# A change to a kernel

A Trainium2 kernel in raw Bass. Each change is traced through the code before it is run; then its result is given, and at the end why.

## The inputs

From the reference program:

~~~python
D_MODEL = 1024
BATCH = 1
SEQ = 256
DEPTH = 2
N_HEADS = 8
N_KV_HEADS = 2
HEAD_DIM = 64
ATTN_WIDTH = N_HEADS * HEAD_DIM
KV_WIDTH = N_KV_HEADS * HEAD_DIM
WINDOW = 128
ROT_DIM = HEAD_DIM // 4
ROPE_THETA = 500000.0
HGRN_HEADS = 4
HGRN_HEAD_DIM = 128
HGRN_WIDTH = HGRN_HEADS * HGRN_HEAD_DIM
CHUNK = 64
NORM_EPS = 1e-6
MASK_VALUE = -1e30
SPLITS = (ATTN_WIDTH, KV_WIDTH, KV_WIDTH, ATTN_WIDTH,
          HGRN_WIDTH, HGRN_WIDTH, HGRN_WIDTH, HGRN_WIDTH,
          D_MODEL, D_MODEL)
IN_WIDTH = 2 * ATTN_WIDTH + 2 * KV_WIDTH + 4 * HGRN_WIDTH + 2 * D_MODEL
N_MIXERS = 2
N_A = (DEPTH + 1) // 2
N_B = DEPTH // 2
A_HEADS = 16
A_QK_DIM = 64
A_V_DIM = 64
A_KV_RANK = 256
IDX_HEADS = 8
IDX_DIM = 64
TOPK_MAX = 256
A_SPLITS = [A_HEADS * A_QK_DIM,
            A_HEADS * A_QK_DIM + A_KV_RANK,
            A_HEADS * A_QK_DIM + A_KV_RANK + IDX_HEADS * IDX_DIM,
            A_HEADS * A_QK_DIM + A_KV_RANK + IDX_HEADS * IDX_DIM + IDX_DIM]
B_HEADS = 8
def setup_inputs(seed=0):
    out = dict(first_inputs(seed))
    for name, value in second_inputs(seed + 1).items():
        if name != "x":
            out[name + "_2"] = value
    return out
def setup_inputs(seed=0):
    import zlib
    import numpy as np
    out = dict(_drawn_inputs(seed))
    spreads = {}
    factors = {'norm_w': 3.656,
     'attn_sinks': 8.0,
     'hgrn_norm_w': 5.477,
     'lb_logits': 8.0,
     'ada_b_2': 3.616,
     'a_kv_norm_2': 8.0,
     'b_subln_2': 8.0}
    for name, (base, spread) in spreads.items():
        noise = np.random.default_rng([zlib.crc32(name.encode()), seed]).standard_normal(out[name].shape)
        drawn = base * np.exp(spread * noise) if base else spread * noise
        out[name] = __import__('jax').numpy.asarray(drawn.astype(out[name].dtype))
    for name, factor in factors.items():
        out[name] = (out[name] * factor).astype(out[name].dtype)
    return out
~~~

## The kernel

This version passes the check below. Parts that the changes do not touch are left out, as marked.

~~~python
from contextlib import ExitStack
import numpy as np
import concourse.bass as bass
from concourse import mybir
ALU = mybir.AluOpType
ACT = mybir.ActivationFunctionType
AX = mybir.AxisListType
F32 = mybir.dt.float32
F32R = mybir.dt.float32r
I32 = mybir.dt.int32
P = 128
T = 256
NT = T // P
# ... lines 14 to 16 left out
HALF = 512
# ... lines 18 to 24 left out
RING = 4
PARTS = 3
# ... lines 27 to 29 left out
QUAD = 4
# ... lines 31 to 38 left out
ADA_ROWS = 32
ADA_GROUPS = [(layer, g) for layer in range(2) for g in range(3)]
ADA_COLS = {0: ((0, 0, 0.0), (1, 2, 1.0)), 1: ((2, 2, 0.0),), 2: ((3, 0, 1.0),)}
ADA_GATE = {1: (0, 0), 2: (1, 2)}
# ... lines 43 to 53 left out
def build_program(nc, I, out):
    with ExitStack() as ctx:
        def sb(name, shape, dt=F32):
            return ctx.enter_context(nc.sbuf_tensor(name, shape, dt))
        sems = {}
        def S(name):
            if name not in sems:
                sems[name] = ctx.enter_context(nc.semaphore(name))
            return sems[name]
        lin_ps = ctx.enter_context(nc.psum_tensor("lin_ps", [P, 4, HALF], F32))
        tmp_ps = ctx.enter_context(nc.psum_tensor("tmp_ps", [P, 4, HALF], F32))
        ring = sb("ring", [P, RING, 4, HALF])
        x = sb("x", [P, NT, D])
        whi = sb("whi", [P, PARTS, 2, HALF], F32R)
        wlo = sb("wlo", [P, PARTS, 2, HALF], F32R)
        hThi = sb("hThi", [P, KT, T], F32R)
        hTlo = sb("hTlo", [P, KT, T], F32R)
        hbhi = sb("hbhi", [P, 2, QUAD, T], F32R)
# ... lines 72 to 85 left out
        invf = sb("invf", [P, ROPE_HALF])
        ang = sb("ang", [P, NT, 2, ROPE_HALF])
        angk = sb("angk", [P, NT, 2, ROPE_HALF])
# ... lines 89 to 94 stand in the diff
        modc = sb("modc", [P, 2, 4, KT])
        gmod = sb("gmod", [P, 2, D])
        relT = sb("relT", [NBUCKET + 1, 16])
        lnp = sb("lnp", [P, 2, D])
        st = sb("st", [P, 3, 2, 8])
        bns = sb("bns", [P, NT, 2, 6])
        mv = sb("mv", [P, NT, 2])
# ... lines 102 to 109 left out
        def at(k, *shape):
            n = int(np.prod(shape))
            v = arena[:, int(k * 1024):int(k * 1024) + n]
            names = " ".join(f"d{j}" for j in range(len(shape)))
            return v if len(shape) == 1 else v.rearrange(
                f"p ({names}) -> p {names}", **{f"d{j}": s for j, s in enumerate(shape)})
# ... lines 116 to 147 left out
        hidden = [at(6, QUAD, T), at(7, QUAD, T)]
        osq = at(6, NT, D)
        iwk, ckv = hs[:, :, T:2 * T], hs[:, :, 2 * T:3 * T]
        done = {}
        turn_tmp, turn_lin = {}, {}
        units, halves, halves_at = [], [], {}
        visits = []
        count = {}
        def bump(name, n=1):
            count[name] = count.get(name, 0) + n
            return count[name]
        def read_of(name):
            if name in turn_tmp:
                n = turn_tmp[name]
                return S(f"tmp_read{n % 2}"), n // 2 + 1
            half, n = turn_lin[name]
            return S(f"lin_read{half}"), n + 1
        def win(w, c0, n, k0=0):
            return w[k0 * P:(k0 + 4) * P, c0:c0 + n].rearrange("(k p) n -> p k n", p=P)
        hT = (hThi, hTlo)
        block = ctx.enter_context(nc.Block())
        @block.tensor
        def _(pe):
            pending = [0]
            lin_last, lin_turns = [1], [0, 0]
            def unit(parts, split):
                n = len(units)
                landed = 16 * len(parts) + (units[n - RING]["landed"] if n >= RING else 0)
                units.append({"parts": parts, "landed": landed})
                if split is None:
                    pending[0] += 1
                else:
                    units[n]["release"] = (S("low_formed"), len(halves) + 2)
                    halves.extend((n, h, split) for h in range(2))
                return n
            def take(*parts):
                n = unit(parts, None)
                pe.wait_ge(S(f"w_landed{n % RING}"), units[n]["landed"])
                return ring[:, n % RING]
            def used(ins):
                n, pending[0] = pending[0], 0
                ins.then_inc(S("w_used"), n)
                value = bump("w_used", n)
                for u in units:
                    if "release" not in u:
                        u["release"] = (S("w_used"), value)
                return S("w_used"), value
            def take_halves(width, *parts):
                first = len(halves)
                unit(parts, width)
                for h in range(2):
                    pe.wait_ge(S("low_formed"), first + h + 1)
                    slot = (first + h) % PARTS
                    yield 2 * h, whi[:, slot], wlo[:, slot]
# ... lines 202 to 206 left out
            def finished(name, event):
                done[name] = event
                halves_at[name] = count.get("half_used", 0), count.get("w_used", 0)
            def wait_read(*names):
                for name in names:
                    pe.wait_ge(*read_of(name))
# ... lines 213 to 228 left out
            def open_lin(name, half=None):
                half = 1 - lin_last[0] if half is None else half
# ... lines 231 to 234 left out
                if n:
                    pe.wait_ge(S(f"lin_read{half}"), n)
# ... lines 237 to 290 left out
            def ada_close():
# ... lines 292 to 301 left out
                if g in ADA_GATE:
                    ps = open_tmp(f"adaG{n}")
                    for h in range(2):
                        row = ADA_ROWS * (ADA_GATE[g][1] + h)
                        mm = pe.matmul(ps[:, h, :], ones[row:row + 1, :], adaacc[row:row + 1, :], start=True, stop=True)
                    close_tmp(mm, f"adaG{n}")
            def ada(n):
# ... lines 309 to 312 left out
                for s in range(n):
# ... lines 314 to 321 left out
                    event = used(mm)
                finished(name, event)
            def attention(name, quads, q, k, v, vw, per, ocols, bufs, fills=None, lag=1, half=None):
# ... lines 325 to 338 left out
                def product(n):
# ... lines 340 to 355 left out
                    event = (S("att_pv"), bump("att_pv"))
                    finished(f"{name}o{i}", event)
                    finished(f"{name}pv{n}", event)
                half = 1 - lin_last[0] if half is None else half
# ... lines 360 to 378 left out
            for L in range(2):
# ... lines 380 to 428 left out
                attention(f"f{L}a", quads_a,
# ... lines 430 to 435 left out
                          half=turn_lin[f"f{L}ho"][0])
# ... lines 437 to 581 left out
        def full_tmp_of(eng, name):
            eng.wait_ge(*done[name])
            n = turn_tmp[name]
            return tmp_ps[:, 2 * (n % 2):2 * (n % 2) + 2, :]
        def full_lin_of(eng, name):
            eng.wait_ge(*done[name])
            half = turn_lin[name][0]
            return lin_ps[:, 2 * half:2 * half + 2, :]
        def read(ins, name):
            ins.then_inc(read_of(name)[0], 1)
        def flat(v):
            return v.rearrange("p a b -> p (a b)")
        @block.sync
        def _(sp):
            for n, unit in enumerate(units):
                if n >= RING:
                    sp.wait_ge(*units[n - RING]["release"])
                slot = ring[:, n % RING]
                for cols, src in unit["parts"]:
                    if isinstance(src, str):
# ... lines 602 to 604 left out
                        sp.dma_start(dst, I["a_w_uv_2"][0, :, r * P:(r + 1) * P, :].rearrange(
                            "h p d -> p h d")).then_inc(S(f"w_landed{n % RING}"), 16)
                    elif src.shape[1] == KT:
                        sp.dma_start(slot.rearrange("p a b -> p (a b)").rearrange("p (k r) -> p k r", k=KT),
                                     src).then_inc(S(f"w_landed{n % RING}"), 16)
                    else:
                        sp.dma_start(slot[:, :, cols], src).then_inc(S(f"w_landed{n % RING}"), 16)
            sp.wait_ge(S("affine"), 4)
            sp.dma_start(out.rearrange("b (i p) d -> p (b i) d", p=P), x[:]).then_inc(S("out_written"), 16)
            sp.wait_ge(S("out_written"), 16)
        @block.gpsimd
        def _(pool):
# ... lines 617 to 622 stand in the diff
            pool.memset(ones[:], 1.0).then_inc(S("ones"), 1)
            step(pool.memset(band[:], 0.0))
            step(pool.affine_select(out=band[:, 0:P], in_=band[:, 0:P], compare_op=ALU.is_gt, fill=NEG, base=0,
# ... lines 626 to 634 left out
            ins.then_inc(S("invf"), 1)
            pool.memset(relT[:], 1.0).then_inc(S("relT_ones"), 1)
            pool.wait_ge(S("levels_both"), 1)
# ... lines 638 to 648 stand in the diff
                ins.then_inc(S("act_step"), 1)
                act.wait_ge(S("act_step"), bump("act_step"))
            act.dma_start(x[:], I["x"].rearrange("b (i p) d -> p (b i) d", p=P)).then_inc(S("x_landed"), 16)
            rows = 0
            for v in (I["norm_w"].rearrange("l (k p) -> (l k) p", p=P),
# ... lines 654 to 656 left out
                act.dma_start(stackA[rows:rows + v.shape[0], :], v).then_inc(S("small_landed"), 16)
                rows += v.shape[0]
            rows = 0
            for v in (I["a_kv_norm_2"].rearrange("l (k p) -> (l k) p", p=P), I["b_subln_2"], I["hgrn_norm_w"],
                      I["ln_g_2"].rearrange("l j (k p) -> (l j k) p", p=P),
                      I["ln_b_2"].rearrange("l j (k p) -> (l j k) p", p=P)):
                act.dma_start(stackB[rows:rows + v.shape[0], :], v).then_inc(S("small_landed"), 16)
                rows += v.shape[0]
# ... lines 665 to 674 left out
                              ).then_inc(S(f"gbias_landed{j}"), 16)
            formed = [0]
            def high_parts(end, plain):
                for n in range(formed[0], min(end, len(halves))):
                    u, h, width = halves[n]
                    if any(event[1] > plain and event[0] is S("w_used")
                           for event in (v["release"] for v in units[max(0, u - 2 * RING):max(0, u - RING + 1)])):
                        return
                    act.wait_ge(S(f"w_landed{u % RING}"), units[u]["landed"])
                    if n >= PARTS:
                        act.wait_ge(S("half_used"), n - PARTS + 1)
                    act.copy(whi[:, n % PARTS, :, 0:width], ring[:, u % RING, 2 * h:2 * h + 2, 0:width]
                             ).then_inc(S("high_formed"), 1)
                    formed[0] = n + 1
            def ahead(name):
                high_parts(halves_at[name][0] + PARTS, halves_at[name][1])
            def full_tmp(name):
                ahead(name)
                return full_tmp_of(act, name)
            def full_lin(name):
                ahead(name)
                return full_lin_of(act, name)
            def high_of(name, k0, cols=None):
                ps = flat(full_tmp(name))
                if cols is None:
                    ins = act.copy(flat(hThi[:, k0:k0 + 4, :]), ps)
                elif isinstance(cols, list):
                    for k, col in enumerate(cols):
                        ins = act.activation(hThi[:, k0 + k, :], ps[:, k * T:(k + 1) * T], ACT.Copy, scale=col)
                else:
                    ins = act.activation(flat(hThi[:, k0:k0 + 4, :]), ps, ACT.Copy, scale=cols)
                ins.then_inc(S("operand_high"), 1)
            def squares(name, ready, after=None):
                if after:
                    ahead(after)
                act.wait_ge(*ready)
# ... lines 711 to 722 stand in the diff
                for s in range(QUAD):
                    ins = act.activation(Pq[n % 2][:, s, 0:W], Pq[n % 2][:, s, 0:W], ACT.Exp,
                                         bias=qst[:, n, 1, s:s + 1], accum_out=qst[:, n, 2, s:s + 1])
                return ins
            def attention(name, quads, per, bufs, sink=False, evacuate={}, lag=1):
                Pq, pT = bufs
                for n in range(len(quads) + lag):
                    if n in evacuate:
                        evacuate[n]()
                    if n < len(quads):
                        ins = exps(name, n, P * (quads[n][0] + 1), Pq)
                        if sink:
                            ins = act.activation(qst[:, n, 3, :], qst[:, n, 4, :], ACT.Exp)
                        ins.then_inc(S(f"{name}exp"), 1)
                    if n >= lag:
                        m = n - lag
                        ps = full_tmp(f"{name}p{m}")
                        if m >= 2:
                            act.wait_ge(*done[f"{name}pv{m - 2}"])
                        w = per * (quads[m][0] + 1) * P
                        read(act.copy(pT[m % 2][:, 0:w], flat(ps)[:, 0:w]), f"{name}p{m}")
# ... lines 744 to 747 left out
            act.wait_ge(*read_of("cols"))
# ... lines 749 to 753 left out
            act.activation(lbw[:, 0:2, :], lbw[:, 0:2, :], ACT.Exp).then_inc(S("lb_exp"), 1)
            act.wait_ge(S("lam_dots"), 1)
            act.activation(lams[:, 0:2], lams[:, 0:2], ACT.Exp).then_inc(S("lam_exp"), 1)
            act.wait_ge(*read_of("relvec"))
            act.dma_start(scratch, relvec).then_inc(S("scratch_written"), 16)
            for L in range(2):
                if L == 0:
                    for j in range(2):
                        gate_bias(0, j)
# ... lines 763 to 769 stand in the diff
                act.wait_ge(*read_of(f"f{L}f"))
                act.activation(gate_p[:], gate_min[:], ACT.Exp)
                act.activation(gate_n[:], gate_max[:], ACT.Exp, scale=-1.0).then_inc(S("f_pn"), 1)
                act.wait_ge(S("f_sum"), L + 1)
                ins = act.activation(gate_lnsum[:], gate_lnsum[:], ACT.Ln)
                if L == 1:
                    ins = act.activation(gate_p[:], gate_p[:], ACT.Ln)
                ins.then_inc(S("f_ln"), 1)
                act.wait_ge(S("f_kexp"), L + 1)
                act.activation(kin[:], gate_max[:], ACT.Exp, scale=-1.0).then_inc(S("f_kin"), 1)
# ... lines 780 to 782 left out
                read(act.copy(qkv[:, :, K0:K0 + 256], ps[:, :, 0:256]), f"f{L}kv")
                ps = full_lin(f"f{L}q")
                read(act.mul(qkv[:, :, 0:HALF], ps, HD ** -0.5), f"f{L}q")
                for lv in range(1, LEVELS + 1):
                    if lv >= 3:
                        ahead(f"f{L}lv{lv - 2}")
                    act.wait_ge(S("level_diff"), LEVELS * L + lv)
                    act.activation(decay[lv % 2][:], decay[lv % 2][:], ACT.Exp).then_inc(S("level_exp"), 1)
# ... lines 791 to 799 left out
                read(act.copy(flat(cross), flat(ps)[:, 0:HALF]), name)
                ps = full_tmp(f"f{L}qT")
                act.wait_ge(S("level_ready"), (LEVELS + 1) * (L + 1))
# ... lines 803 to 809 stand in the diff
                attention(f"f{L}a", [(i, g) for i in range(NT) for g in range(2)], QUAD,
                          (Pq_first, pT_first), True,
# ... lines 812 to 816 left out
                for h in range(2):
                    high_of(f"f{L}mT{h}", 4 - 4 * h)
# ... lines 819 to 825 stand in the diff
                    if name == "s0":
                        act.wait_ge(*read_of("adaT0"))
                    else:
                        act.wait_ge(S("folded"), 2 * layer + j)
                    for k in range(4):
                        kk = 4 * h + k
                        ins = act.activation(flat(hs)[:, kk * T:(kk + 1) * T], ps[:, k * T:(k + 1) * T], ACT.Identity,
                                             bias=modc[:, layer, 2 * j, kk:kk + 1],
                                             scale=modc[:, layer, 2 * j + 1, kk:kk + 1])
                    read(ins, f"{name}hT{h}")
            def norm_weights(n):
                if n:
                    act.wait_ge(S("affine"), n)
                for k, v in enumerate((I["ln_g_2"], I["ln_b_2"])):
                    act.dma_start(lnp[:, k, :], v[n // 2, n % 2].partition_broadcast(P)
                                  ).then_inc(S("lnp_landed"), 16)
            def mlp(name, layer):
                mixed(name, layer, 1)
                for g in range(8):
                    if g == 1:
                        norm_weights(2 * layer + 1)
                        if layer == 0:
                            gate_bias(1, 0)
# ... lines 849 to 856 stand in the diff
            read(act.copy(ikT[:], ps[:, 0, 0:T]), "s0ik")
            ps = full_lin("s0misc")
            act.copy(ckv[:], ps[:, :, 0:T]).then_inc(S("s0ckv"), 1)
            read(act.mul(iw[:], ps[:, :, T:T + 8], 8 ** -0.5 * HD ** -0.5), "s0misc")
            act.wait_ge(S("s0ckv"), 1)
# ... lines 862 to 868 stand in the diff
                for g in range(2):
                    n = 2 * i + g
# ... lines 871 to 874 left out
                    for a in range(2):
                        ins = act.activation(Pq_second[n % 2][:, 2 * a:2 * a + 2, 0:W],
                                             ps[:, a, 0:2 * W].rearrange("p (j w) -> p j w", j=2), ACT.Relu)
# ... lines 878 to 883 left out
            for r in range(2):
                ps = full_tmp(f"s0wuk{r}")
                read(act.copy(wukT[:, r, :], flat(ps)), f"s0wuk{r}")
            for i in range(NT):
                ps = full_lin(f"s0v{i}")
                read(act.copy(vv[:, i, :], flat(ps)), f"s0v{i}")
            for h in range(2):
                ps = full_tmp(f"s0k{h}")
                read(act.copy(flat(kT[:, 4 * h:4 * h + 4, :]), flat(ps)), f"s0k{h}")
            quads = [(i, g) for i in range(NT) for g in range(4)]
# ... lines 894 to 900 stand in the diff
                for part, dst, scale in (("q", qT, HD ** -0.5), ("k", kT, 1.0)):
                    ps = full_lin(f"s2{part}{n}")
                    read(act.mul(flat(dst[:, 4 * n:4 * n + 4, :]), flat(ps), scale), f"s2{part}{n}")
# ... lines 904 to 906 left out
            for n in range(2):
                ps = full_lin(f"s2v{n}")
                read(act.copy(vv[:, :, n * HALF:(n + 1) * HALF], ps), f"s2v{n}")
# ... lines 910 to 933 stand in the diff
            def low_of(name, k0, cols=None):
                ps = flat(full_tmp_of(dve, name))
                dve.wait_ge(S("operand_high"), bump("operand_low"))
                hi, lo = hThi[:].bitcast(F32), hTlo
                if cols is None:
                    ins = dve.tensor_tensor(flat(lo[:, k0:k0 + 4, :]), ps, flat(hi[:, k0:k0 + 4, :]), ALU.subtract)
                elif isinstance(cols, list):
                    for k, col in enumerate(cols):
                        ins = dve.scalar_tensor_tensor(lo[:, k0 + k, :], ps[:, k * T:(k + 1) * T], col,
                                                       hi[:, k0 + k, :], ALU.mult, ALU.subtract)
                else:
                    ins = dve.scalar_tensor_tensor(flat(lo[:, k0:k0 + 4, :]), ps, cols, flat(hi[:, k0:k0 + 4, :]),
                                                   ALU.mult, ALU.subtract)
# ... lines 947 to 954 left out
            dve.tensor_tensor(levelmask[:, 1:, :], levelge[:, 1:LEVELS, :], levelge[:, 2:, :], ALU.subtract
                              ).then_inc(S("levels_both"), 1)
            ps = full_tmp_of(dve, "cols")
            dve.tensor_copy(colA[:], ps[:, 0, 0:P])
            read(dve.tensor_copy(colB[:], ps[:, 0, P:P + 5 + 8 * KT]), "cols")
            ps = full_tmp_of(dve, "relvec")
# ... lines 961 to 968 left out
            for c in range(2):
                ins = dve.tensor_scalar(angk[:, :, c, :], ang[:, :, c, :], 1.0 / TURN, 0.25 * c, ALU.mult, ALU.add)
            step(ins)
            step(dve.tensor_scalar(angk[:], angk[:], ROUNDER, None, ALU.add))
            step(dve.tensor_scalar(angk[:], angk[:], -ROUNDER, None, ALU.add))
            for part in TURN_PARTS:
                step(dve.scalar_tensor_tensor(ang[:], angk[:], -part, ang[:], ALU.mult, ALU.add))
# ... lines 976 to 979 left out
            dve.tensor_tensor(lbw[:, 0:2, :], lbw[:, 0:2, :], lbw[:, 2, :].unsqueeze(1).broadcast_to([P, 2, 4]),
                              ALU.subtract).then_inc(S("lb_max"), 1)
# ... lines 982 to 999 left out
            def ada_close():
# ... lines 1001 to 1014 left out
                if g in ADA_GATE:
                    row = ADA_GATE[g][0]
                    ps = full_tmp_of(dve, f"adaG{n}")
                    dve.wait_ge(S(f"gbias_landed{row}"), 16 * (layer + 1))
                    read(dve.scalar_tensor_tensor(gmod[:, row, :], flat(ps), 1.0, gmod[:, row, :], ALU.add, ALU.add),
                         f"adaG{n}")
            def ada():
                ada_close()
                name, slab = visits[visited[0]]
                ps = full_tmp_of(dve, name)
                if slab % KT == 0:
                    read(dve.tensor_copy(adaacc[:], ps[:, 0, :]), name)
                else:
                    dve.wait_ge(*read_of(visits[visited[0] - 1][0]))
                    read(dve.tensor_tensor(adaacc[:], ps[:, 0, :], adaacc[:], ALU.add), name)
                visited[0] += 1
            def softmax(name, n, quads, mask, Pq):
                i, g = quads[n]
                W = P * (i + 1)
                ps = full_tmp_of(dve, f"{name}s{n}")
                if n >= 2:
                    dve.wait_ge(*done[f"{name}p{n - 2}"])
                buf = Pq[n % 2]
                for a in range(2):
                    ins = dve.tensor_tensor(buf[:, 2 * a:2 * a + 2, 0:W],
                                            ps[:, a, 0:2 * W].rearrange("p (j w) -> p j w", j=2),
                                            mask(i, g, a), ALU.add)
                read(ins, f"{name}s{n}")
                dve.wait_ge(*read_of(f"{name}s{n}"))
                return buf[:, :, 0:W]
            def maximum(name, n, g, scores, sink=None):
                step(dve.tensor_reduce(qst[:, n, 0, :], scores, AX.X, ALU.max))
                if sink is not None:
                    step(dve.tensor_tensor(qst[:, n, 0, :], qst[:, n, 0, :], sink, ALU.max))
                    dve.tensor_tensor(qst[:, n, 4, :], sink, qst[:, n, 0, :], ALU.subtract)
                dve.tensor_scalar(qst[:, n, 1, :], qst[:, n, 0, :], -1.0, None, ALU.mult
                                  ).then_inc(S(f"{name}max"), 1)
            def by_slot(v):
                return v.rearrange("p (j a) -> p a j", a=2)
            def slots(v):
# ... lines 1055 to 1061 stand in the diff
                ada()
                for h in range(2):
                    low_of(f"f{L}hT{h}", 4 * h,
# ... lines 1065 to 1069 left out
                if L == 1:
                    step(dve.tensor_tensor(flat(gate_lnsum), flat(gate_p), flat(gate_n), ALU.add))
                    for h in range(4):
                        ins = dve.scalar_tensor_tensor(gate_p[:, h, :], gate_n[:, h, :], lbw[:, 3, h:h + 1],
                                                       gate_p[:, h, :], ALU.mult, ALU.add)
                    ins.then_inc(S("f_sum"), 1)
                else:
                    dve.tensor_tensor(flat(gate_lnsum), flat(gate_p), flat(gate_n), ALU.add
                                      ).then_inc(S("f_sum"), 1)
                dve.wait_ge(S("f_ln"), L + 1)
                step(dve.tensor_tensor(flat(gate_p), flat(gate_p if L else gate_min), flat(gate_lnsum), ALU.subtract))
                dve.tensor_tensor(flat(gate_max), flat(gate_max), flat(gate_lnsum), ALU.add
# ... lines 1082 to 1084 left out
                step(dve.tensor_tensor_scan(flat(G), chunkmask[:], flat(gate_p), 0.0, ALU.mult, ALU.add))
# ... lines 1086 to 1092 left out
                dve.wait_ge(*read_of(f"f{L}qh"))
                dve.nop().then_inc(S("level_ready"), 1)
                def differences(lv):
                    buf = decay[lv % 2]
                    if lv >= 3:
                        dve.wait_ge(*done[f"f{L}lv{lv - 2}"])
# ... lines 1099 to 1108 left out
                    else:
                        g = G.rearrange("p h (c t) -> p h c t", c=4)
                        d = buf.rearrange("p h (c t) -> p h c t", c=4)
                        def end(c):
# ... lines 1113 to 1126 left out
                def gather(lv):
                    ps = flat(full_tmp_of(dve, f"f{L}lv{lv}"))
                    if lv == 0:
                        dve.wait_ge(S("levels"), 1)
                    else:
                        dve.wait_ge(*read_of(f"f{L}lv{lv - 1}"))
                    read(dve.copy_predicated(scor[:], levelmask[:, lv, :].bitcast(I32).unsqueeze(1).broadcast_to([P, 8, P]),
                                             ps.rearrange("p (n t) -> p n t", n=8)), f"f{L}lv{lv}")
                def rotate():
                    dve.wait_ge(*read_of(f"f{L}kv"))
                    dve.wait_ge(*read_of(f"f{L}q"))
                    dve.wait_ge(S("trig"), 1)
                    for i in range(NT):
# ... lines 1140 to 1146 left out
                        dve.tensor_tensor(x1, ropet[:, 0], ropet[:, 1], ALU.subtract)
                        step(dve.tensor_tensor(x2, ropet[:, 2], ropet[:, 3], ALU.add))
# ... lines 1149 to 1162 left out
                ps = full_tmp_of(dve, f"f{L}kT")
                read(dve.tensor_copy(flat(kTd), flat(ps)[:, 0:2 * T]), f"f{L}kT")
                dve.wait_ge(S("f_hsq"), L + 1)
                if L == 0:
                    dve.memset(st[:, 0, :, 4:8], 1.0)
# ... lines 1168 to 1174 stand in the diff
                                            ps[:, i, :].rearrange("p (h d) -> p h d", h=4),
                                            st[:, 2, i, 0:4].unsqueeze(2).broadcast_to([P, 4, P]), ALU.mult)
                read(ins, f"f{L}ho")
                dve.wait_ge(*read_of(f"f{L}ho"))
                dve.wait_ge(*read_of(f"f{L}g"))
# ... lines 1180 to 1187 left out
                def total(n):
                    i, g = quads[n]
                    dve.wait_ge(S(f"{name}exp"), n + 1)
                    step(dve.tensor_tensor(qst[:, n, 2, :], qst[:, n, 2, :], qst[:, n, 3, :], ALU.add))
                    dve.reciprocal(by_slot(rden[:, i, 4 * g:4 * g + 4]), slots(qst[:, n, 2, :])
                                   ).then_inc(S(f"{name}prob"), 1)
                for n, (i, g) in enumerate(quads):
# ... lines 1195 to 1202 left out
                dve.wait_ge(*done[f"{name}o1"])
# ... lines 1204 to 1209 left out
                dve.wait_ge(*read_of(f"{name}o0"))
                dve.wait_ge(*read_of(f"f{L}z"))
# ... lines 1212 to 1214 left out
                dve.wait_ge(*read_of(f"f{L}gh0"))
                dve.wait_ge(*read_of(f"f{L}gh1"))
# ... lines 1217 to 1220 left out
                for c in range(2):
# ... lines 1222 to 1224 left out
                    dve.wait_ge(*read_of(f"f{L}ua{c}"))
                    dve.wait_ge(*read_of(f"f{L}uh{c}"))
                    dve.tensor_tensor(hs[:, :, cols], hs[:, :, cols], gh[:, :, cols], ALU.add
# ... lines 1228 to 1230 left out
                for c in range(2):
                    cols = slice(c * HALF, (c + 1) * HALF)
# ... lines 1233 to 1239 stand in the diff
                                               ALU.mult, ALU.mult)
            ins.then_inc(S("s0x"), 1)
            def mixed(name):
                for h in range(2):
                    dve.wait_ge(*read_of(f"{name}hT{h}"))
                    whole = flat(hs)[:, 4 * h * T:4 * (h + 1) * T]
                    step(dve.tensor_copy(flat(hThi[:, 4 * h:4 * h + 4, :]), whole))
                    dve.tensor_tensor(flat(hTlo[:, 4 * h:4 * h + 4, :]), whole,
                                      flat(hThi[:, 4 * h:4 * h + 4, :].bitcast(F32)), ALU.subtract
                                      ).then_inc(S("mixed_low"), 1)
            def residual(name, n, after):
                if n < 3:
                    layer, j = (n + 1) // 2, (n + 1) % 2
                    shift, scale = modc[:, layer, 2 * j, :], modc[:, layer, 2 * j + 1, :]
                    g, b = (colB[:, 5 + (4 * v + n) * KT:5 + (4 * v + n + 1) * KT] for v in range(2))
                    for m in ((0,), (1, 2))[j]:
                        dve.wait_ge(*read_of(f"adaT{3 * layer + m}"))
                    step(dve.tensor_tensor(fold[:], b, scale, ALU.mult))
                    step(dve.tensor_tensor(shift, shift, fold[:], ALU.add))
                    dve.tensor_tensor(scale, scale, g, ALU.mult).then_inc(S("folded"), 1)
                dve.wait_ge(*read_of(f"adaG{3 * (n // 2) + n % 2 + 1}"))
                for c in range(2):
# ... lines 1262 to 1265 left out
                    dve.wait_ge(*read_of(f"{name}y{c}"))
                    step(dve.scalar_tensor_tensor(x[:, :, cols], x[:, :, cols], ALPHA, hs[:, :, cols],
                                                  ALU.mult, ALU.add))
                    for i in range(NT):
                        ins = dve.bn_stats(bns[:, i, c, :], x[:, i, cols])
                step(ins)
                for i in range(NT):
# ... lines 1273 to 1279 stand in the diff
                ins.then_inc(S(f"{after}x"), 1)
                if n == 3:
                    affine(n, after)
            def affine(n, after):
                dve.wait_ge(S(f"{after}x"), 1)
                dve.wait_ge(S("lnp_landed"), 32 * (n + 2))
                if n < 3:
                    dve.wait_ge(*done[f"{after}hT1"])
# ... lines 1288 to 1290 left out
                for i in range(NT):
                    ins = dve.tensor_tensor(x[:, i, :], x[:, i, :], lnp[:, 1, :], ALU.add)
                ins.then_inc(S("affine"), 1)
                dve.wait_ge(S("affine"), n + 1)
            def mlp(name, n, after, filled):
# ... lines 1296 to 1307 stand in the diff
                        ada()
                residual(name, n, after)
            def biased(i, g, a):
                return Mbias[:, 4 * g + a:4 * g + 4:2, 0:P * (i + 1)][:, :, ::-1]
            mixed("s0")
# ... lines 1313 to 1319 stand in the diff
            for i in range(NT):
                for g in range(2):
                    n = 2 * i + g
                    W = P * (i + 1)
                    dve.wait_ge(*read_of(f"s0idx{i}{g}"))
                    for s in range(QUAD):
# ... lines 1326 to 1329 left out
                        else:
                            ins = dve.scalar_tensor_tensor(isc[:, i, 0:W], r, v, isc[:, i, 0:W], ALU.mult, ALU.add)
# ... lines 1332 to 1335 left out
            ps = flat(full_tmp_of(dve, "s0ckvT"))
# ... lines 1337 to 1340 left out
            for i in range(NT):
                v = isc[:, i, i * P:(i + 1) * P]
                ins = dve.tensor_tensor(v, v, band[:, P:T], ALU.add)
# ... lines 1344 to 1365 left out
            for n, (i, g) in enumerate(quads):
                W = P * (i + 1)
                scores = softmax("s0", n, quads, biased, Pq_second)
                step(dve.tensor_tensor(scores, scores, isc[:, i, 0:W].unsqueeze(1).broadcast_to([P, QUAD, W]), ALU.add))
# ... lines 1370 to 1385 left out
            def combine(n):
# ... lines 1387 to 1395 left out
                for j in range(2):
                    ins = dve.scalar_tensor_tensor(Pq_second[n % 2][:, j, 0:W], Pq_second[n % 2][:, 2 + j, 0:W],
                                                   qst[:, n, 3, 2 + j:3 + j], Pq_second[n % 2][:, j, 0:W], ALU.mult, ALU.add)
                ins.then_inc(S("s2prob"), 1)
            def heads_variance(i):
                dve.wait_ge(S("s2osq"), i + 1)
                step(dve.tensor_reduce(st[:, 0, i, :], osq[:, i, :].rearrange("p (h d) -> p h d", h=8), AX.X, ALU.add))
# ... lines 1403 to 1409 stand in the diff
                                       st[:, 2, i, :].unsqueeze(2).broadcast_to([P, 8, P]), ALU.mult), f"s2o{i}")
            for n, (i, g) in enumerate(quads):
# ... lines 1412 to 1427 left out
def kernel(**inputs):
# ... lines 1429 to 1432 left out
    for name in _INS:
        a = np.ascontiguousarray(inputs[name])
        arrays[f"in_{name}"] = a
        args[name] = nc.dram_tensor(f"in_{name}", a.shape, mybir.dt.from_np(a.dtype), kind="ExternalInput").ap()
    onehot = bucket_onehot()
    arrays["onehot_table"] = onehot
    args["onehot"] = nc.dram_tensor("onehot_table", onehot.shape, F32, kind="ExternalInput").ap()
# ... lines 1440 to 1443 left out
~~~

## The check

Each version is built for the chip and then run in the instruction-level simulator with its race detector on. The run must end, and the outputs must be finite and agree with the reference within bounds. A version can fail by a data race, a semaphore race, a deadlock, NaN or inf, wrong values, a read of memory that it has not written, or a refusal by the build. The simulator fills memory that was never written with NaN and refuses most reads of bytes that still belong to an earlier tile.

## Change 1, to the kernel above

~~~diff
--- before.py
+++ after.py
@@ -89,6 +89,7 @@
         trig = sb("trig", [P, NT, 2, ROPE_HALF])
         lbw = sb("lbw", [P, 6, 4])
         lams = sb("lams", [P, 8])
+        half = sb("half", [P, NT, 8])
         csil = sb("csil", [P, KT, ADA_ROWS])
         ones = sb("ones", [P, P])
         adaacc = sb("adaacc", [P, HALF])
@@ -617,6 +618,8 @@
             def step(ins):
                 ins.then_inc(S("pool_step"), 1)
                 pool.wait_ge(S("pool_step"), bump("pool_step"))
+            pool.memset(half[:], -0.5).then_inc(S("half"), 1)
+            pool.wait_ge(S("half"), 1)
             step(pool.memset(ident[:], 0.0))
             pool.affine_select(out=ident[:], in_=ident[:], compare_op=ALU.not_equal, fill=1.0, base=0,
                                pattern=[[-1, P]], channel_multiplier=1).then_inc(S("ident"), 1)
@@ -638,11 +641,35 @@
             pool.affine_select(out=levelmask[:, 1:, :], in_=levelmask[:, 1:, :], compare_op=ALU.is_gt, fill=0.0,
                                base=0, pattern=[[0, LEVELS - 1], [1, P]], channel_multiplier=-1
                                ).then_inc(S("levels"), 1)
-            for n, (u, h, width) in enumerate(halves):
-                pool.wait_ge(S("high_formed"), n + 1)
-                pool.tensor_tensor(wlo[:, n % PARTS, :, 0:width], ring[:, u % RING, 2 * h:2 * h + 2, 0:width],
-                                   whi[:, n % PARTS, :, 0:width].bitcast(F32), ALU.subtract
-                                   ).then_inc(S("low_formed"), 1)
+            formed = [0]
+            def lows(end):
+                for n in range(formed[0], min(end, len(halves))):
+                    u, h, width = halves[n]
+                    pool.wait_ge(S("high_formed"), n + 1)
+                    pool.tensor_tensor(wlo[:, n % PARTS, :, 0:width], ring[:, u % RING, 2 * h:2 * h + 2, 0:width],
+                                       whi[:, n % PARTS, :, 0:width].bitcast(F32), ALU.subtract
+                                       ).then_inc(S("low_formed"), 1)
+                    formed[0] = n + 1
+            def rstd(name, v, y, after=None):
+                if after:
+                    lows(halves_at[after][0] + PARTS)
+                pool.wait_ge(S(f"{name}var"), 1)
+                power = half[:, :, 0] if len(v.shape) == 2 and v.shape[1] == NT else half[:, 0, :] if len(v.shape) == 2 else half[:]
+                pool.tensor_tensor(y, v, power, ALU.pow).then_inc(S(f"{name}rstd"), 1)
+            row, one = st[:, 1, :, 0], st[:, 2, :, 0]
+            rstd("f0", row, one)
+            rstd("f0h", st[:, 1], st[:, 2], "f0ho")
+            rstd("f1", row, one, "f0out1")
+            rstd("f1h", st[:, 1], st[:, 2], "f1ho")
+            rstd("n", row, one, "f1out1")
+            rstd("s0c", row, one, "s0misc")
+            rstd("s0ln", mv[:, :, 1], one, "s0y1")
+            rstd("s1ln", mv[:, :, 1], one, "s1y1")
+            for i in range(NT):
+                rstd(f"s2h{i}", st[:, 1, i, :], st[:, 2, i, :], f"s2o{i}")
+            rstd("s2ln", mv[:, :, 1], one, "s2y1")
+            rstd("s3ln", mv[:, :, 1], one, "s3y1")
+            lows(len(halves))
         @block.scalar
         def _(act):
             def step(ins):
@@ -711,12 +738,6 @@
                 for i in range(NT):
                     ins = act.activation(hs[:, i, :], x[:, i, :], ACT.Square, accum_out=st[:, 0, i, 0:1])
                 ins.then_inc(S(f"{name}ss"), 1)
-            def rough_rsqrt(name, v, y, after=None):
-                if after:
-                    ahead(after)
-                act.wait_ge(S(f"{name}var"), 1)
-                step(act.activation(y, v, ACT.Ln))
-                act.activation(y, y, ACT.Exp, scale=-0.5).then_inc(S(f"{name}rough"), 1)
             def exps(name, n, W, Pq):
                 ahead(f"{name}s{n}")
                 act.wait_ge(S(f"{name}max"), n + 1)
@@ -763,7 +784,6 @@
                     squares("f0", (S("x_landed"), 16))
                 else:
                     squares("f1", read_of("f0out1"), "f0out1")
-                rough_rsqrt(f"f{L}", st[:, 1, :, 0], st[:, 2, :, 0])
                 for h in range(2):
                     high_of(f"f{L}hT{h}", 4 * h, [colA[:, 8 * L + k:8 * L + k + 1] for k in range(4 * h, 4 * h + 4)])
                 ahead(f"f{L}f")
@@ -803,7 +823,6 @@
                 read(act.copy(flat(qTa), flat(ps)), f"f{L}qT")
                 ps = full_lin(f"f{L}ho")
                 act.activation(hs[:, :, 0:HALF], ps, ACT.Square).then_inc(S("f_hsq"), 1)
-                rough_rsqrt(f"f{L}h", st[:, 1], st[:, 2])
                 def gate(name, dst):
                     ps = full_lin(name)
                     read(act.activation(dst, ps, ACT.Sigmoid), name)
@@ -819,7 +838,6 @@
             squares("n", read_of("f1out1"), "f1out1")
             act.wait_ge(S("scratch_written"), 16)
             act.dma_start(Mbias, bass.AP(scratch.tensor, 0, [[1, P], [DIST, 16], [1, T]])).then_inc(S("Mbias"), 16)
-            rough_rsqrt("n", st[:, 1, :, 0], st[:, 2, :, 0])
             def mixed(name, layer, j):
                 for h in range(2):
                     ps = flat(full_tmp(f"{name}hT{h}"))
@@ -849,8 +867,12 @@
                     ps = full_tmp(f"{name}u{g}")
                     if g >= 2:
                         act.wait_ge(S(f"{name}act"), g - 1)
-                    read(act.activation(flat(hidden[g % 2]), flat(ps), ACT.Relu), f"{name}u{g}")
-                rough_rsqrt(f"{name}ln", mv[:, :, 1], st[:, 2, :, 0], f"{name}y1")
+                    act.activation(flat(hidden[g % 2]), flat(ps), ACT.Relu).then_inc(S(f"{name}relu"), 1)
+                    act.wait_ge(*read_of(f"{name}u{g}"))
+                    if g >= 2:
+                        act.wait_ge(*done[f"{name}hb{g - 2}"])
+                    act.copy(flat(hbhi[:, g % 2]), flat(hidden[g % 2])).then_inc(S(f"{name}hbhi"), 1)
+                ahead(f"{name}y1")
             mixed("s0", 0, 0)
             norm_weights(0)
             ps = full_tmp("s0ik")
@@ -862,7 +884,6 @@
             for i in range(NT):
                 ins = act.activation(hs[:, i, 0:T], ckv[:, i, :], ACT.Square, accum_out=st[:, 0, i, 0:1])
             ins.then_inc(S("s0css"), 1)
-            rough_rsqrt("s0c", st[:, 1, :, 0], st[:, 2, :, 0])
             ps = full_lin("s0iq")
             read(act.copy(flat(iqT), flat(ps)), "s0iq")
             for i in range(NT):
@@ -894,7 +915,7 @@
             attention("s0", quads, QUAD, (Pq_second, pT_second))
             for h in range(2):
                 high_of(f"s0oT{h}", 4 * h)
-            rough_rsqrt("s0ln", mv[:, :, 1], st[:, 2, :, 0], "s0y1")
+            ahead("s0y1")
             mlp("s1", 0)
             mixed("s2", 1, 0)
             for n in range(2):
@@ -910,24 +931,17 @@
             def heads_norm(i):
                 ps = full_lin(f"s2o{i}")
                 act.activation(osq[:, i, :], flat(ps), ACT.Square).then_inc(S("s2osq"), 1)
-                rough_rsqrt(f"s2h{i}", st[:, 1, i, :], st[:, 2, i, :])
             attention("s2", quads, 2, (Pq_second, pT_second), evacuate={8: lambda: heads_norm(0)}, lag=2)
             heads_norm(1)
             for h in range(2):
                 high_of(f"s2oT{h}", 4 * h, lams[:, 4:5])
-            rough_rsqrt("s2ln", mv[:, :, 1], st[:, 2, :, 0], "s2y1")
+            ahead("s2y1")
             mlp("s3", 1)
         @block.vector
         def _(dve):
             def step(ins):
                 ins.then_inc(S("dve_step"), 1)
                 dve.wait_ge(S("dve_step"), bump("dve_step"))
-            def rsqrt(name, v, y, w):
-                dve.wait_ge(S(f"{name}rough"), 1)
-                step(dve.tensor_tensor(w, y, y, ALU.mult))
-                step(dve.tensor_tensor(w, w, v, ALU.mult))
-                step(dve.tensor_scalar(w, w, -0.5, 1.5, ALU.mult, ALU.add))
-                step(dve.tensor_tensor(y, y, w, ALU.mult))
             def variance(name, ss, v, n, eps):
                 dve.wait_ge(S(f"{name}ss"), 1)
                 dve.tensor_scalar(v, ss, 1.0 / n, eps, ALU.mult, ALU.add).then_inc(S(f"{name}var"), 1)
@@ -1055,7 +1069,7 @@
                 return v.rearrange("p (a j) -> p a j", a=2)
             for L in range(2):
                 variance(f"f{L}", st[:, 0, :, 0], st[:, 1, :, 0], D, EPS)
-                rsqrt(f"f{L}", st[:, 1, :, 0], st[:, 2, :, 0], st[:, 0, :, 0])
+                dve.wait_ge(S(f"f{L}rstd"), 1)
                 for i in range(NT):
                     ins = dve.tensor_scalar(hs[:, i, :], x[:, i, :], st[:, 2, i, 0:1], None, ALU.mult)
                 ins.then_inc(S("f_scaled"), 1)
@@ -1168,7 +1182,7 @@
                 dve.tensor_reduce(st[:, 0, :, 0:4], hs[:, :, 0:HALF].rearrange("p i (h d) -> p i h d", h=4),
                                   AX.X, ALU.add).then_inc(S(f"f{L}hss"), 1)
                 variance(f"f{L}h", st[:, 0], st[:, 1], P, EPS)
-                rsqrt(f"f{L}h", st[:, 1], st[:, 2], st[:, 0])
+                dve.wait_ge(S(f"f{L}hrstd"), 1)
                 ps = full_lin_of(dve, f"f{L}ho")
                 for i in range(NT):
                     ins = dve.tensor_tensor(hs[:, i, HALF:D].rearrange("p (h d) -> p h d", h=4),
@@ -1233,7 +1247,7 @@
                     ps = full_lin_of(dve, f"f{L}out{c}")
                     read(dve.tensor_tensor(x[:, :, cols], x[:, :, cols], ps, ALU.add), f"f{L}out{c}")
             variance("n", st[:, 0, :, 0], st[:, 1, :, 0], D, EPS)
-            rsqrt("n", st[:, 1, :, 0], st[:, 2, :, 0], st[:, 0, :, 0])
+            dve.wait_ge(S("nrstd"), 1)
             dve.wait_ge(S("lnp_landed"), 32)
             for i in range(NT):
                 ins = dve.scalar_tensor_tensor(x[:, i, :], x[:, i, :], st[:, 2, i, 0:1], lnp[:, 0, :],
@@ -1273,7 +1287,7 @@
                     ins = dve.bn_aggr(mv[:, i, :], bns[:, i, :, :])
                 step(ins)
                 dve.tensor_scalar(mv[:, :, 1], mv[:, :, 1], LN_EPS, None, ALU.add).then_inc(S(f"{name}lnvar"), 1)
-                rsqrt(f"{name}ln", mv[:, :, 1], st[:, 2, :, 0], st[:, 0, :, 0])
+                dve.wait_ge(S(f"{name}lnrstd"), 1)
                 for i in range(NT):
                     ins = dve.tensor_scalar(x[:, i, :], x[:, i, :], mv[:, i, 0:1], st[:, 2, i, 0:1],
                                             ALU.subtract, ALU.mult)
@@ -1296,12 +1310,11 @@
                 mixed(name)
                 affine(n - 1, name)
                 for g in range(8):
-                    dve.wait_ge(*read_of(f"{name}u{g}"))
-                    if g >= 2:
-                        dve.wait_ge(*done[f"{name}hb{g - 2}"])
+                    ps = flat(full_tmp_of(dve, f"{name}u{g}"))
                     h = flat(hidden[g % 2])
-                    step(dve.tensor_tensor(h, h, h, ALU.mult))
-                    step(dve.tensor_copy(flat(hbhi[:, g % 2]), h))
+                    dve.wait_ge(S(f"{name}relu"), g + 1)
+                    read(dve.tensor_tensor(h, ps, h, ALU.mult), f"{name}u{g}")
+                    dve.wait_ge(S(f"{name}hbhi"), g + 1)
                     dve.tensor_tensor(flat(hblo[:, g % 2]), h, flat(hbhi[:, g % 2].bitcast(F32)), ALU.subtract
                                       ).then_inc(S(f"{name}act"), 1)
                     if g in filled:
@@ -1313,7 +1326,7 @@
             dve.wait_ge(S("s0css"), 1)
             dve.tensor_scalar(st[:, 1, :, 0], st[:, 0, :, 0], 1.0 / T, LN_EPS, ALU.mult, ALU.add
                               ).then_inc(S("s0cvar"), 1)
-            rsqrt("s0c", st[:, 1, :, 0], st[:, 2, :, 0], st[:, 0, :, 0])
+            dve.wait_ge(S("s0crstd"), 1)
             for i in range(NT):
                 ins = dve.tensor_scalar(ckv[:, i, :], ckv[:, i, :], st[:, 2, i, 0:1], None, ALU.mult)
             ins.then_inc(S("s0ckvn"), 1)
@@ -1403,7 +1416,7 @@
                 dve.tensor_scalar(st[:, 1, i, :], st[:, 0, i, :], 1.0 / P, LN_EPS, ALU.mult, ALU.add
                                   ).then_inc(S(f"s2h{i}var"), 1)
             def heads_scaled(i):
-                rsqrt(f"s2h{i}", st[:, 1, i, :], st[:, 2, i, :], st[:, 0, i, :])
+                dve.wait_ge(S(f"s2h{i}rstd"), 1)
                 ps = full_lin_of(dve, f"s2o{i}")
                 read(dve.tensor_tensor(hs[:, i, :].rearrange("p (h d) -> p h d", h=8),
                                        flat(ps).rearrange("p (h d) -> p h d", h=8),
~~~

### Trace

1. Hunks, in order.
- `half`, [P, NT, 8] fp32, 64 bytes a partition.
- Pool: memset of `half` with semaphore `half`, wait 1.
- Pool: the single low-parts loop becomes `lows(end)`, interleaved with twelve `rstd` calls using `ALU.pow` on `st` and `mv`.
- Act: `rough_rsqrt` and its calls leave; two become `ahead(...)`.
- Act `mlp`: Relu increments `relu`, then a wait on DVE's read, then a copy into `hbhi`.
- DVE: `rsqrt` becomes waits on `...rstd`; the mlp square becomes `ps * h`.

2. Name `half`. Does the tensor collide with the local names `half`? `open_lin` and `attention` take it as a parameter, and `read_of` and `full_lin_of` assign it locally. Only `rstd` reads the outer one. The semaphore and tensor share a name, as `ones` and `S("ones")` do in the printed code. The value -0.5 is waited for before any pow, which orders the Q7 cores as well.

3. Shapes. `row` is `st[:, 1, :, 0]`, [P, 2]: power is `half[:, :, 0]`, [P, 2]. For `f0h`, `st[:, 1]` is [P, 2, 8] with `half[:]`. For `s2h0`, `st[:, 1, 0, :]` is [P, 8], since 8 is not NT, so `half[:, 0, :]`. All agree. Operands lie in SBUF, so GpSimd may touch them. Whether pow is accepted on Pool the Trainium skill does not say; that remains a build risk.

4. Semaphore names. `variance("f0h")` raises `f0hvar`; pool waits on it and raises `f0hrstd`; DVE waits on `f{L}hrstd`. Likewise `nvar`/`nrstd`, `s0cvar`/`s0crstd`, `s0lnvar`/`s0lnrstd` and `s2h{i}var`/`s2h{i}rstd`. Each is raised once. Pool's order f0, f0h, f1, f1h, n, s0c, s0ln, s1ln, s2h0, s2h1, s2ln, s3ln follows the order of DVE's printed consumers.

5. Values. pow(v, -0.5) replaces Ln, Exp and one Newton step, so it should be at least as close. The old scratch `st[:, 0]` is no longer overwritten. For f0h, `dve.memset(st[:, 0, :, 4:8], 1.0)` happens at L = 0 only. At L = 1 those columns still hold 1.0, because the printed squares write only column 0 and the reduce only 0:4. So the unused half is initialised and finite. The matching `after` names exist: `s2o0` and `s2o1` come from `finished(f"{name}o{i}", event)`.

6. Ordering on `st`. Pool writes `st[:, 2]` after `...var`, which DVE raises after its earlier uses. DVE writes the next `st[:, 1]` after waiting for the previous rstd, so pool's read is over. This holds for f0, for f1h, and for s3ln at the end.

7. The mlp, g = 0. Act: `full_tmp("s1u0")`, Relu into `hidden[0]`, `relu`=1, then a wait on `read_of("s1u0")`. DVE: waits for PE, `relu`>=1, `h = ps * h`, raising the tmp read. Act copies to `hbhi[:, 0]`, `hbhi`=1. DVE subtracts, `act`=1. relu(x) times x is relu squared for either sign. Only one PSUM operand is in the DVE instruction, and ACT's read of the bank precedes DVE's through `relu`, so no collision. PE reopening the turn waits for DVE's increment, which follows ACT's read.

8. Middle trip, g = 2. Act waits `act`>=1, so the subtract of g = 0 has read `hidden[0]`. Then Relu, the read wait, and `done["s1hb0"]` before overwriting `hbhi[:, 0]`. DVE lost its own wait on `hb0`; is `hblo[:, 0]` still guarded? DVE waits `hbhi`>=3, raised by the copy after that wait, so yes. Trip g = 7 repeats this with `act`>=6 and `hb5`. DVE's in-place write of h reaches its subtract through read, copy and `hbhi`. s3 has its own semaphores.

9. New blocking on Act. At g+1 Act holds until DVE multiplies, and DVE may first run `ada()` when `g in filled`. That needs PE's ada visit. Before holding, Act ran `ahead` to `halves_at[u]`+3. If PE's ada stood behind all of hb{g} after u{g+1}, more than three halves might be needed and a cycle would arise. If ada stands before it, or next to u{g+1}, nothing is missing. PE's mlp loop is in left-out lines 437 to 581, so this does not close.

10. Pool blocking. Old pool formed lows as soon as highs came. Now, before rstd, it demands `halves_at[after][0] + PARTS`. PE cannot have consumed past `halves_at` at that point, and with PARTS = 3 slots Act could not form further either, until the next `half_used`. So pool withholds nothing that Act could have formed there, if PE consumes no halves between `after` and what depends on the rstd.

11. Does the demand exceed what Act gives? `high_parts` can return early on `event[1] > plain`. Pool then waits for `high_formed` until a later `ahead`. For f1, Act goes on from `squares` to `high_of("f1hT0")`, whose `ahead` precedes its wait, so an ada placed before hT lets it proceed. For s0ln and s2ln `ahead("s0y1")` and `ahead("s2y1")` come first, and then `mixed` calls `full_tmp`. An ada visit behind an rstd-dependent step would instead form a cycle through pool. Visit positions are left out; open.

12. `f0` has no `after`; the old Act waited there without forming highs too, so pool's stop there adds little beyond the old one.

13. Removed Act waits on `...var`. After `f_hsq`, Act no longer waits for DVE's reduce of `hs[:, :, 0:HALF]`. Would the next gate overwrite it? `dst` of `gate` is in left-out lines. For s0c the next printed Act write is `iqT`, not the printed `hs[:, i, 0:T]`. For s2h, `osq[:, 0]` and `osq[:, 1]` are disjoint. In f1, `squares` waits for `f0out1`, read by DVE after those uses.

14. Weighing. Names, shapes, values and the mlp handshake close. A slot cycle through Act's new hold or pool's `lows`, on unseen visit placement, is the main risk of failure; a race at the gate's destination and refusal of pow are lesser. The riskiest new access is DVE's `hblo` write without its own `hb` wait, closed by `dve.wait_ge(S(f"{name}hbhi"), g + 1)`. A pass is forecast by a narrow margin.

Verdict before the run: it passes the check (chance of passing: 56 in 100).

### Result

The version deadlocked.

~~~text
DeadlockException: Deadlock detected!
simulate(): machine quiescent with 20 timeline(s) still parked — deadlock:
  core 0 I-1317: parked on SemWait { wait: SyncWait { sync_type: semaphore, id: 106, ant_name: Some("tmp_read0"), wait_mode: sem_ge_imm, wait_value: Some(18), wait_reg: None }, receive_overhead_ns: 12 }
  core 0 I-6845: parked on SemWait { wait: SyncWait { sync_type: semaphore, id: 108, ant_name: Some("w_used"), wait_mode: sem_ge_imm, wait_value: Some(17), wait_reg: None }, receive_overhead_ns: 0 }
  core 0 I-7319: parked on SemWait { wait: SyncWait { sync_type: semaphore, id: 151, ant_name: Some("high_formed"), wait_mode: sem_ge_imm, wait_value: Some(61), wait_reg: None }, receive_overhead_ns: 35 }
[cut]
~~~

## Trying a fix

Step 11 found this cycle. Pool's `lows` awaits `high_formed` 61, withholding `rstd`; 61 is half 60, likely first past `f0out1`, where Act returned on `plain`. SP parks on `w_used` 17; likely PE, on `tmp_read0` 18, turn 34. Message cut. Pool needs Act's stop.

~~~diff
--- before.py
+++ after.py
@@ -643,7 +643,10 @@
                                ).then_inc(S("levels"), 1)
             formed = [0]
-            def lows(end):
+            def lows(end, plain):
                 for n in range(formed[0], min(end, len(halves))):
                     u, h, width = halves[n]
+                    if any(event[1] > plain and event[0] is S("w_used")
+                           for event in (v["release"] for v in units[max(0, u - 2 * RING):max(0, u - RING + 1)])):
+                        return
                     pool.wait_ge(S("high_formed"), n + 1)
                     pool.tensor_tensor(wlo[:, n % PARTS, :, 0:width], ring[:, u % RING, 2 * h:2 * h + 2, 0:width],
@@ -653,5 +656,5 @@
             def rstd(name, v, y, after=None):
                 if after:
-                    lows(halves_at[after][0] + PARTS)
+                    lows(halves_at[after][0] + PARTS, halves_at[after][1])
                 pool.wait_ge(S(f"{name}var"), 1)
                 power = half[:, :, 0] if len(v.shape) == 2 and v.shape[1] == NT else half[:, 0, :] if len(v.shape) == 2 else half[:]
@@ -670,5 +673,5 @@
             rstd("s2ln", mv[:, :, 1], one, "s2y1")
             rstd("s3ln", mv[:, :, 1], one, "s3y1")
-            lows(len(halves))
+            lows(len(halves), count["w_used"])
         @block.scalar
         def _(act):
~~~

With the same end, the same `plain` value and the same test, `lows` asks for no half that Act's `ahead` of that name declined, so all `rstd` calls with an `after` are mended at once. Halves consumed before `after` still pass the test, and the last call takes the rest. No memory or semaphore is added. The remaining risks are Act's hold in `mlp` against an `ada` visit, and a race uncovered by the removed Act waits. Chance of passing: 70 in 100.

The patched version passed the check.

The pass confirms that Pool's unmatched demand closed the cycle; the patched version was not run on a chip. The patch cures the fault and keeps the change. It gives up only low parts that Pool might have formed before a pow, and it leaves one test written twice. That half 60 is the first past `f0out1`, and that PE is the parked engine, were guesses at left-out lines. The hold in `mlp` stayed and passed.

## Why change 1 failed

The deciding rule comes from the code: one engine's queue must not block on work which another deliberately postpones until after something that stands behind that block. Before the change, Pool's loop had only later low parts behind each wait, and the rough root and its refinement ran on Act and DVE, so a half that Act put off held back nothing else. A chip would hang too (not run); the Trainium skill's page on hangs lists unsatisfiable semaphore waits as a cause.

The trace in hindsight. Step 11 reached the place: "`high_parts` can return early on `event[1] > plain`. Pool then waits for `high_formed`". It then left the matter open and step 14 forecast a pass. Its comfort for f1, that "an ada placed before hT lets it proceed", follows Act alone: in the printed DVE loop `ada()` stands after the wait on `f{L}rstd`.

Step 10 asks the wrong question: "pool withholds nothing that Act could have formed there" looks at what Pool holds back, not at whether Act will supply what Pool demands. It weighed only the PARTS limit on forming and left out the ring slots freed by `w_used`. The printed `ahead` passes two arguments to `high_parts`, while `lows` took only the first.

Step 1 also miscounts: three `rough_rsqrt` calls become `ahead(...)`, not two, since the one in `mlp` becomes `ahead(f"{name}y1")`; this has no part in the fault.

Step 9's suspected Act hold is not shown to be a fault: the patched version keeps those lines and passes. The same holds for the refusal of pow feared in steps 3 and 14, and for the gate race of steps 13 and 14.

To carry over. When a wait loop that ran alone on an engine is given other work behind it, check it against every stop condition of the loop feeding it (here `event[1] > plain` as well as the count): before the new work it must demand nothing that its supplier may put off until after that very work. Repeating the supplier's test, as here, is one way to ensure that.
